# A change to a kernel

A Trainium2 kernel in raw Bass. Each change is traced through the code before it is run; then its result is given, and at the end why.

## The inputs

From the reference program:

~~~python
D_MODEL = 1024
BATCH = 1
SEQ = 256
DEPTH = 1
HEAD_DIM = 64
N_HEADS = D_MODEL // HEAD_DIM
N_FOX_HEADS = N_HEADS // 2
N_SB_HEADS = N_HEADS - N_FOX_HEADS
FOX_WIDTH = N_FOX_HEADS * HEAD_DIM
SB_WIDTH = N_SB_HEADS * HEAD_DIM
MIX_WIDTH = FOX_WIDTH + SB_WIDTH
IN_COLS = 3 * FOX_WIDTH + N_FOX_HEADS + 3 * SB_WIDTH
D_FF = ((8 * D_MODEL // 3 + 127) // 128) * 128
CONV_WIDTH = 3
BLOCK_Q = 128
EPS = 1e-6
DEPTH_2 = 2
N_MIXERS = 2
N_HEADS_2 = 8
HEAD_DIM_2 = D_MODEL // N_HEADS_2
ATTN_WIDTH = N_HEADS_2 * HEAD_DIM_2
BLOCK = 256
TOPK_BLOCKS = 3
QUERY_CHUNK = 32
D_FF_2 = int(math.ceil((8 * D_MODEL / 3) / 256) * 256)
N_ATTN_LAYERS = (DEPTH_2 + 1) // 2
N_CONV_LAYERS = DEPTH_2 // 2
_drawn_inputs = setup_inputs
def setup_inputs(seed=0):
    out = dict(first_inputs(seed))
    for name, value in second_inputs(seed + 1).items():
        if name != "x":
            out[name + "_2"] = value
    return out
def setup_inputs(seed=0):
    import zlib
    import numpy as np
    out = dict(_drawn_inputs(seed))
    spreads = {}
    factors = {'conv_b': 4.444, 'norm_mix_2': 4.657, 'norm_ffn_2': 6.76, 'q_gain_2': 8.0, 'k_gain_2': 8.0}
    for name, (base, spread) in spreads.items():
        noise = np.random.default_rng([zlib.crc32(name.encode()), seed]).standard_normal(out[name].shape)
        drawn = base * np.exp(spread * noise) if base else spread * noise
        out[name] = __import__('jax').numpy.asarray(drawn.astype(out[name].dtype))
    for name, factor in factors.items():
        out[name] = (out[name] * factor).astype(out[name].dtype)
    return out
~~~

## The kernel

This version passes the check below. Parts that the changes do not touch are left out, as marked.

~~~python
from contextlib import ExitStack
import concourse.bass as bass
from concourse import mybir
F32 = mybir.dt.float32
F32R = mybir.dt.float32r
ACT = mybir.ActivationFunctionType
ALU = mybir.AluOpType
AX = mybir.AxisListType
P = 128
T = 256
D = 1024
KT = D // P
# ... lines 13 to 25 left out
ADA = 24
ADA_W = 2048
# ... lines 28 to 54 left out
PIECES = ((0, 0, 15), (0, 16, 31), (0, 32, 47), (1, 0, 15), (1, 16, 31), (1, 32, 39), (1, 40, 47))
def at(const, step, i):
    return const if i is None else i * step + const
def heads_at(plan, c, h):
    return [head for head, slot in enumerate(plan) if slot == (c, h)]
def cols(const, step, i, size):
    return slice(const, const + size) if i is None else bass.ds(i * step + const, size)
def model_kernel(nc, x, attn_norm_g, w_in, forget_bias, fox_out_g, sb_out_g, w_out, ffn_norm_g, w_up,
# ... lines 63 to 65 left out
    with ctx:
# ... lines 67 to 77 left out
        ada_acc = sb("ada_acc", [P, 3, ADA_W])
# ... lines 79 to 87 left out
        ones = sb("ones", [P, P])
# ... lines 89 to 96 left out
        before = sb("before", [P, 2, P])
# ... lines 98 to 165 left out
        x_tok = ada_acc[:, 0, :].rearrange("p (t n) -> p t n", n=D)
        gate_row, gate_diag = ada_acc[:, 1, 0:D], ada_acc[:, 1, D:2 * D].rearrange("p (k n) -> p k n", n=P)
        o_sb = ada_acc[:, 2, :].rearrange("p (t n) -> p t n", n=D)
        bank = [ctx.enter_context(nc.psum_tensor(f"bank{n}", [P, 512], F32)) for n in range(8)]
# ... lines 170 to 178 left out
        ada_red = sem("ada_red")
        mod_done = sem("mod_done")
# ... lines 181 to 239 left out
        qk_a = sem("qk_a")
# ... lines 241 to 289 left out
        def rows(a, k=None):
            a = a if k is None else a[:, k, :]
# ... lines 292 to 301 left out
        def _(sp):
# ... lines 303 to 332 left out
            for n, (_, col) in enumerate(order1):
# ... lines 334 to 341 left out
            for n, (_, col) in enumerate(order2):
# ... lines 343 to 347 left out
            for n, (_, col) in enumerate(order3):
# ... lines 349 to 359 left out
        def _(pool):
            pool.memset(ident[:], 0.0).then_inc(consts, 1)
            pool.memset(ones[:], 1.0).then_inc(consts, 1)
# ... lines 363 to 381 left out
            for l in range(2):
                for s in range(3):
# ... lines 384 to 386 left out
                    if l:
                        pool.wait_ge(ada_red, s + 1)
                        pool.memset(ada_acc[:, s, :], 0.0).then_inc(ada_zero, 1)
                    first = ADA * l + 8 * s
                    if first == 0:
                        for n in range(3):
                            pool.memset(ada_acc[:, n, :], 0.0).then_inc(ada_zero, 1)
# ... lines 394 to 398 left out
                        for n, (pad, value) in enumerate(((q_pad, 1.0), (k_fox, 0.0), (k_pad, 0.0))):
                            for half in range(2):
                                if n or half:
                                    pool.wait_ge(pad_set, 2 * n + half)
                                pool.memset(pad[64 * (1 - half):64 * (2 - half), half:8:2, :], value).then_inc(pad_set, 1)
                    with pool.Fori(int(first == 0), 4) as i:
                        for j in range(2):
                            pool.wait_ge(ada_used, at(first + j - 1, 2, i))
                            fetch(j, i)
        @block.scalar
        def _(act):
# ... lines 410 to 424 left out
            def norm(n, m=None, shift=None, late=None):
                if late is not None:
# ... lines 427 to 436 left out
                if m is None:
                    return
                for j in range(4):
                    act.wait_ge(hx_ready, 8 * m + 2 * j + 2)
                    if shift is None:
# ... lines 442 to 474 left out
            def down_layer(c0):
# ... lines 476 to 482 left out
                if c0 == DOWN1:
                    act.wait_ge(final_sq_r, 1)
                    for k in range(KT):
                        act.activation(both_gain[:, k, :], ones[:], ACT.Identity, bias=eps[:], scale=final_sq[:, k:k + 1]
# ... lines 487 to 636 left out
            def head_rms(n):
                a, y = (h_a[:], h_y[:]) if n % 2 == 0 else (q_rms[:, 0, :], q_rms[:, 1, :])
                act.wait_ge(qk_a, n + 1)
# ... lines 640 to 642 left out
            def attend2(c, half):
                for h in heads_at(VALUES2, c, half):
                    act.wait_ge(pv2_done, h + 1)
                    act.activation(ot_hi[:, h, :], bank[5 + h % 2][:, 0:T], ACT.Copy).then_inc(o2_hi, 1)
                for h in heads_at(PROBS2, c, half):
# ... lines 648 to 651 left out
                for h in heads_at(SCORES2, c, half):
# ... lines 653 to 692 left out
        def _(dve):
# ... lines 694 to 706 left out
            def ada(n, i=None):
                s, k = n % ADA // 8, n % 8
                if n % 8 == 0 or i is not None:
# ... lines 710 to 713 left out
                dve.scalar_tensor_tensor(ada_acc[:, s, :], ada_raw[:, n % 2, :], silu_c[:, cols(k, ada_step[0], i, 1)],
                                         ada_acc[:, s, :], ALU.mult, ALU.add).then_inc(ada_used, 1)
            ada_step = [4]
            def norm(n, gain, shift=None, late=None):
                if late is not None:
# ... lines 719 to 731 left out
                def rest(j):
                    dve.wait_ge(h_hi, 8 * hn[0] + 2 * j + 2)
                    pair = slice(2 * j, 2 * j + 2)
                    if shift is None:
# ... lines 736 to 771 left out
            def update(src, j, gate):
                pair = slice(2 * j, 2 * j + 2)
                if gate is None:
# ... lines 775 to 783 left out
            def gated_pair(c, pair, p, i, convolve):
                gate, val = bank[2 * (p % 2)], bank[2 * (p % 2) + 1]
                if convolve:
                    for half, (src, done) in enumerate(((gate, gate_conv), (val, val_conv))):
                        dve.wait_ge(cv_lin, at(4 * pair + 2 * half + 2, 8, i))
                        for tap in (1, 0):
                            lag = 2 - tap
                            for q in (2 * half, 2 * half + 1):
                                tile, base = V_TAP[tap]
                                f = half * FT + 2 * p + q % 2
# ... lines 794 to 806 left out
                if pair or i is not None:
# ... lines 808 to 813 left out
            def gated_layer(c0, pair0, straight, convolve, ada0=None):
                def step(c, pair, p, i, j=None):
                    split(c + 2, i)
                    split(c + 3, i)
                    if ada0 is not None and i is not None:
# ... lines 819 to 866 left out
            def modulation(piece):
                l, first, last = PIECES[piece]
                dve.wait_ge(ada_red, piece + 1)
                link(dve.tensor_tensor(mod[:, l, first:last + 1], bank[7][:, first:last + 1],
                                       vec[:, 3, 6 * KT * l + first:6 * KT * l + last + 1], ALU.add))
                dve.sem_inc(mod_done, 1)
                for n, (sc, g) in enumerate(((SC_M, V_MIX2), (SC_F, V_FFN2))):
                    if first <= sc <= last:
                        link(dve.scalar_tensor_tensor(gain2[:, 2 * l + n, :], mod[:, l, sc:sc + KT], 1.0,
                                                      vec[:, 0, g + KT * l:g + KT * (l + 1)], ALU.add, ALU.mult))
# ... lines 877 to 889 left out
            for n in range(4):
                first = KT if n == 0 else 0
                dve.wait_ge(v_turned, n + 1)
                dve.tensor_copy(vec[:, n, first:ROWS[n]], bank[V_BANKS[n]][:, first:ROWS[n]]).then_inc(vec_ready, 1)
# ... lines 894 to 902 left out
            def place(c):
# ... lines 904 to 912 left out
                else:
# ... lines 914 to 916 left out
                    for half in range(2):
                        rows = slice(64 * half, 64 * half + 64)
                        ins = dve.tensor_scalar(pad[rows, 4 * g + half:4 * g + 4:2, :], src[rows], scale, None, ALU.mult)
# ... lines 920 to 958 left out
                                            bank[6 + t][:].rearrange("p (h d) -> p h d", d=64),
                                            rinv[:, 0:8, t:t + 1].broadcast_to([P, 8, 64]), ALU.mult)
                ins.then_inc(o_fox, 1)
            def attend(c, h):
                for n in heads_at(PROBS1, c, h):
                    if n >= 8:
                        stick_sum(n - 8)
                for n in heads_at(SCORES1, c, h):
                    fox_shift(n) if n < 8 else stick_parts(n - 8)
                for n in heads_at(PROBS1, c, h):
                    if n >= 8:
                        stick_mask(n - 8)
            def output_mean(g):
                dve.wait_ge(oss_ready, g + 1)
                dve.tensor_scalar(small[:, g, 2:4], small[:, g, 0:2], -0.5 / 512, -0.5 * EPS, ALU.mult,
                                  ALU.add).then_inc(oms_ready, 1)
            def output_norm(g):
                dve.wait_ge(oy, g + 1)
                a, y, t4, r4 = small[:, g, 2:4], small[:, g, 6:8], small[:, 2 + g, 0:2], small[:, 2 + g, 2:4]
                link(dve.tensor_tensor(t4, y, y, ALU.mult))
                link(dve.tensor_tensor(t4, t4, a, ALU.mult))
                link(dve.scalar_tensor_tensor(r4, t4, 1.5, y, ALU.add, ALU.mult))
                for t in range(2):
                    o = o_tok[:, t, g * 512:(g + 1) * 512]
                    dve.tensor_scalar(o, o if g == 0 else bank[6 + t][:], r4[:, t:t + 1], None, ALU.mult).then_inc(on_ready, 1)
            def output_lo(g):
                for j in (2 * g, 2 * g + 1):
                    dve.wait_ge(ot1_hi, j + 1)
                    for k in (2 * j, 2 * j + 1):
                        hi, lo = (fox_hi, fox_lo) if g == 0 else (act_hi, act_lo)
                        ins = dve.scalar_tensor_tensor(lo[:, k, :], bank[2 + j][:, (k % 2) * T:(k % 2 + 1) * T],
                                                       vcol(0, V_FOX + k), hi[:, k, :].bitcast(F32), ALU.mult, ALU.subtract)
                    ins.then_inc(ot1_lo, 1)
            EARLY = ((1, 1), (4, 1), (7, 1), (10, 1), (11, 1))
            for c in range(14):
                for h in range(2):
                    if (c, h) == (0, 1):
                        dve.wait_ge(f_rows_done, 1)
                        dve.tensor_scalar(f_z, bank[2][0:8, 0:T], fbias[:], None, ALU.add).then_inc(f_z_ready, 1)
                    if (c, h) == (1, 0):
                        dve.wait_ge(f_act, 1)
                        link(dve.tensor_scalar(f_neg[:], bank[2][:, 0:16].rearrange("p (t n) -> p t n", n=8), -1.0, 0.0,
                                               ALU.mult, ALU.max))
                        dve.wait_ge(f_act, 3)
                        dve.tensor_tensor(nlf[:], f_neg[:], f_log[:], ALU.add).then_inc(nlf_ready, 1)
                    if (c, h) == (1, 1):
                        dve.wait_ge(cum_done, 1)
                        dve.tensor_copy(f_rows, bank[3][0:4, :]).then_inc(f_rows_ready, 1)
                        dve.tensor_scalar(f_cum[:], bank[2][:, 16:32].rearrange("p (t n) -> p t n", n=8), -1.0, None,
                                          ALU.mult).then_inc(cum_ready, 1)
                    if (c, h) in EARLY:
                        place(c)
                    if c < LAST:
                        split_unit(c + 2, h)
                    if (c, h) == (8, 1):
                        fox_outputs()
                    attend(c, h)
                    if c >= LAST:
                        split_unit(c + 2, h)
                    if h == 1 and c < 12 and (c, h) not in EARLY:
                        place(c)
                    if (c, h) == (9, 1):
                        output_mean(0)
                        output_norm(0)
                    if (c, h) == (10, 1):
                        output_lo(0)
                    if (c, h) in ADA_AT1:
                        ada(ADA_AT1.index((c, h)))
            output_mean(1)
            output_norm(1)
            output_lo(1)
            for n in range(len(ADA_AT1), 16):
                ada(n)
            add_up(OUT1)
            norm(1, lambda k: vcol(0, V_FFN + k), late=(UP1 + 1, 0))
            split_unit(UP1 + 1, 1)
            modulation(0)
            link(dve.tensor_tensor(both2[:], gain2[:, 0, :], vec[:, 0, V_FINAL:V_FINAL + KT], ALU.mult))
            gated_layer(UP1, 0, 1, True)
            down_layer(DOWN1, 16, None)
# ... lines 1039 to 1045 stand in the diff
                a, src = (h_a[:], bank[7][:]) if n % 2 == 0 else (q_rms[:, 0, :], bank[7][:, 0:4])
                dve.tensor_scalar(a, src, -0.5 / P, -0.5 * EPS, ALU.mult, ALU.add).then_inc(qk_a, 1)
            def head_norm(n):
                dve.wait_ge(qk_y, n + 1)
                a, y, t = (h_a[:], h_y[:], h_t[:]) if n % 2 == 0 else (q_rms[:, 0, :], q_rms[:, 1, :], q_rms[:, 2, :])
                link(dve.tensor_tensor(t, y, y, ALU.mult))
                link(dve.tensor_tensor(t, t, a, ALU.mult))
                if n % 2:
                    link(dve.scalar_tensor_tensor(q_rstd[:, n // 2, :], t, 1.5, y, ALU.add, ALU.mult))
                    dve.sem_inc(qk_norm, 1)
                else:
                    link(dve.scalar_tensor_tensor(t, t, 1.5, y, ALU.add, ALU.mult))
                    dst = k2[:, 2 * (n // 2):2 * (n // 2) + 2, :]
                    dve.scalar_tensor_tensor(dst, dst, qk_gain[:], t.rearrange("p (t n) -> p t n", n=T),
                                             ALU.mult, ALU.mult).then_inc(qk_norm, 1)
            def attend2(c, half):
                for h in heads_at(VALUES2, c, half):
                    dve.wait_ge(o2_hi, h + 1)
                    dve.tensor_tensor(ot_lo[:, h, :], bank[5 + h % 2][:, 0:T], ot_hi[:, h, :].bitcast(F32),
                                      ALU.subtract).then_inc(o2_lo, 1)
                for s in heads_at(SCORES2, c, half):
                    dve.wait_ge(s2_done, s + 1)
                    b = bank[2 + s % 2]
                    rq = [q_rstd[:, s // 2, 2 * (s % 2) + t:2 * (s % 2) + t + 1] for t in range(2)]
                    dve.scalar_tensor_tensor(logit2[:, s % 2, 0:P], b[:, 0:P], rq[0], causal[:, P:T], ALU.mult, ALU.add)
                    link(dve.scalar_tensor_tensor(logit2[:, s % 2, P:3 * P], b[:, P:3 * P], rq[1], causal[:],
                                                  ALU.mult, ALU.add))
                    dve.tensor_reduce(nmax[:, s, 0:1], logit2[:, s % 2, 0:P], AX.X, ALU.max, negate=True)
                    dve.tensor_reduce(nmax[:, s, 1:2], logit2[:, s % 2, P:3 * P], AX.X, ALU.max,
                                      negate=True).then_inc(m2_ready, 1)
            def weights2(s):
                dve.wait_ge(e2_ready, s + 1)
                link(dve.reciprocal(rinv[:, s, :], rowsum[:, s, :]))
                for t, (lo, hi) in enumerate(((0, P), (P, 3 * P))):
                    ins = dve.tensor_scalar(prob2[:, s % 2, lo:hi], prob2[:, s % 2, lo:hi], rinv[:, s, t:t + 1], None,
                                            ALU.mult)
                ins.then_inc(p2_ready, 1)
            for c in range(14):
                for h in range(2):
                    if h == 1 and c - 1 in QK_AT:
                        head_norm(QK_AT.index(c - 1))
                    split_unit(QKV + c + 2, h)
                    if h == 0 and c - 1 in QK_AT:
                        head_mean(QK_AT.index(c - 1))
                    if h == 1 and c in V_AT:
                        n = V_AT.index(c)
                        dve.wait_ge(unit_done, 2 * (QKV + c) + 2)
                        dve.tensor_copy(v2[:, :, CW * n:CW * (n + 1)], bank[c % 2][:].rearrange("p (t n) -> p t n", n=T)
                                        ).then_inc(v2_ready, 1)
                    attend2(c, h)
                    if 2 <= c < 6:
                        final_residual(2 * (c - 2) + h)
                    if (c, h) in ADA_AT2:
# ... lines 1099 to 1104 stand in the diff
            modulation(3)
            gated_layer(UP2, PAIRS, 3, False, ADA + 8)
            down_layer(DOWN2, ADA + 16, lambda k: mod[:, 0, G_F + k:G_F + k + 1])
            norm(4, lambda k: gain2[:, 2, k:k + 1], shift=lambda k: mod[:, 1, SH_M + k:SH_M + k + 1], late=(IN3 + 1, 0))
            split_unit(IN3 + 1, 1)
            modulation(4)
            for c in range(12):
                split(IN3 + c + 2)
                g = c // 3
                src = bank[c % 2][:].rearrange("p (t n) -> p t n", n=T)
                dve.wait_ge(unit_done, 2 * (IN3 + c) + 2)
                if c % 3 == 0:
                    link(dve.tensor_copy(cgate, src))
                    dve.sem_inc(proj_free, 1)
                elif c % 3 == 1:
                    dve.tensor_tensor(cu, src, cgate, ALU.mult).then_inc(cu_ready, 1)
                    dve.wait_ge(cu_ready, g + 1)
                    dve.sem_inc(proj_free, 1)
                    for tap in (1, 0):
                        lag = 2 - tap
                        for t in range(2):
                            if tap == 1:
                                dve.wait_ge(sc_lin, 2 * g + t + 1)
                            else:
                                dve.wait_ge(sc_tap, 4 * g + t + 1)
                            dve.scalar_tensor_tensor(short[:, t, lag:T], cu[:, t, 0:T - lag],
                                                     vcol(0, V_CONV2 + KT * tap + 2 * g + t), short[:, t, lag:T],
                                                     ALU.mult, ALU.add).then_inc(sc_tap, 1)
                else:
                    dve.wait_ge(sc_tap, 4 * g + 4)
                    dve.tensor_tensor(bprod, src, short, ALU.mult).then_inc(sc_out, 1)
                    dve.wait_ge(sc_out, g + 1)
                    dve.sem_inc(proj_free, 1)
                    dve.wait_ge(sc_hi, g + 1)
                    pair = slice(2 * g, 2 * g + 2)
                    dve.tensor_tensor(ot_lo[:, pair, :], bprod, ot_hi[:, pair, :].bitcast(F32),
                                      ALU.subtract).then_inc(sc_lo, 1)
            split(OUT3 + 2)
            split(OUT3 + 3)
            add_up(OUT3, lambda k: mod[:, 1, G_M + k:G_M + k + 1])
            modulation(5)
            norm(5, lambda k: gain2[:, 3, k:k + 1], shift=lambda k: mod[:, 1, SH_F + k:SH_F + k + 1], late=(UP3 + 1, 0))
            split_unit(UP3 + 1, 1)
            modulation(6)
            gated_layer(UP3, 2 * PAIRS, 1, False)
            down_layer(DOWN3, None, None)
        @block.tensor
        def _(pe):
            def products(dst, a_hi, a_lo, b_hi, b_lo, start, stop):
                pe.matmul(dst, a_hi, b_hi, start=start, stop=False, skip_group_check=True)
                pe.matmul(dst, a_hi, b_lo, start=False, stop=False, skip_group_check=True)
                return pe.matmul(dst, a_lo, b_hi, start=False, stop=stop, skip_group_check=True)
            def half_chunk(c, h, dst, src_hi, src_lo, i=None, operand=None, moving=False):
                u = 2 * c + h
                pe.wait_ge(lo_ready, at(u + 1, 8, i))
                whi, wlo = unit(w_hi, u), unit(w_lo, u)
                if operand is not None:
                    arriving(u, h, dst, src_hi, src_lo, operand)
                    return
                for k in range(4 * h, 4 * h + 4):
                    for t in range(2):
                        o = dst[:, t * T:(t + 1) * T]
                        first, last = k == 0 and t == 0, k == KT - 1
                        if moving:
                            w = slice((k % 4) * CW, (k % 4 + 1) * CW)
                            tok = slice(t * P, (t + 1) * P)
                            ins = products(o, src_hi[:, k, tok], src_lo[:, k, tok], whi[:, w], wlo[:, w], first, last)
                        else:
                            w = slice((k % 4) * CW + t * P, (k % 4) * CW + (t + 1) * P)
                            ins = products(o, whi[:, w], wlo[:, w], src_hi[:, k, :], src_lo[:, k, :], first, last)
                ins.then_inc(unit_done, 1)
            def arriving(u, h, dst, src_hi, src_lo, operand):
                for j in (2 * h, 2 * h + 1):
                    tiles = [(k, t, slice((k % 4) * CW + t * P, (k % 4) * CW + (t + 1) * P)) for k in (2 * j, 2 * j + 1)
                             for t in range(2)]
                    pe.wait_ge(h_hi, 8 * operand + 2 * j + 2)
                    for k, t, w in tiles:
                        o = dst[:, t * T:(t + 1) * T]
                        pe.matmul(o, unit(w_hi, u)[:, w], src_hi[:, k, :], start=k == 0 and t == 0, stop=False,
                                  skip_group_check=True)
# ... lines 1185 to 1193 left out
            def output_chunk(c0, n, h, k_hi, k_lo, ready=None):
# ... lines 1195 to 1199 left out
                for outputs in (range(4),) if n < 3 else (range(2), range(2, 4)):
                    for r in tiles:
                        k = 4 * (n // 2) + 2 * h + r
                        if ready is not None and outputs[0] == 0:
# ... lines 1204 to 1215 left out
            def square_sums(n):
                if n == 2:
                    pe.wait_ge(both_ready, KT)
                for j in range(4):
                    pe.wait_ge(sq_ready, 4 * n + j + 1)
                    for k in (2 * j, 2 * j + 1):
                        w = both_gain[:, k, :] if n == 2 else ones[:]
                        ins = pe.matmul(bank[SUM_BANK[n]][:, 0:T], w, scr[:, k, :], start=k == 0, stop=k == KT - 1)
                ins.then_inc(ss_ready, 1)
            def final_sums():
                for j in range(4):
                    for k in (2 * j, 2 * j + 1):
                        ins = pe.matmul(bank[FINAL_BANK][:, 0:T], ones[:], scr[:, k, :], start=k == 0, stop=k == KT - 1)
                    ins.then_inc(final_ss, 1)
            def gated_layer(c0, pair0, straight, norm_no):
                def step(c, pair, p, i, operand=None):
                    if pair > 1 or i is not None:
                        pe.wait_ge(prod_ready, at(pair - 1, 2, i))
                    chunk(c, bank[2 * (p % 2)], act_hi, act_lo, i, operand)
                    chunk(c + 1, bank[2 * (p % 2) + 1], act_hi, act_lo, i)
                for p in range(straight):
                    step(c0 + 2 * p, pair0 + p, p, None, norm_no if p == 0 else None)
                with pe.Fori(0, (PAIRS - straight) // 2) as i:
                    for j in range(2):
                        p = straight + j
                        step(c0 + 2 * p, pair0 + p, p, i)
            def down_layer(c0, pair0):
                def rows(d, i=None):
                    pe.wait_ge(hid_lo_r, at(pair0 + d + 1, 4, i))
                    for h in range(2):
                        u = 2 * (c0 + d) + h
                        pe.wait_ge(lo_ready, at(u + 1, 8, i))
                        kt = 2 * d + h
                        for o in range(KT):
                            w = slice(o * P, (o + 1) * P)
                            ins = products(bank[4 + o // 2][:, (o % 2) * T:(o % 2 + 1) * T], unit(w_hi, u)[:, w],
                                           unit(w_lo, u)[:, w], hid_hi[:, cols(kt, 8, i, 1), :], hid_lo[:, cols(kt, 8, i, 1), :],
                                           kt == 0 and o % 2 == 0, False)
                        ins.then_inc(unit_done, 1)
                rows(0)
                rows(1)
                with pe.Fori(0, 2) as i:
                    for j in range(4):
                        rows(2 + j, i)
                pe.wait_ge(hid_lo_r, pair0 + 11)
                pe.wait_ge(lo_ready, 2 * (c0 + 11))
                for j in range(4):
                    for h in range(2):
                        u, kt = 2 * (c0 + 10) + h, 20 + h
                        for o in (2 * j, 2 * j + 1):
                            w = slice(o * P, (o + 1) * P)
                            ins = products(bank[4 + j][:, (o % 2) * T:(o % 2 + 1) * T], unit(w_hi, u)[:, w],
                                           unit(w_lo, u)[:, w], hid_hi[:, kt, :], hid_lo[:, kt, :], False, h == 1)
                        if j == 3:
                            ins.then_inc(unit_done, 1)
                    if j < 3:
                        ins.then_inc(bank_done, 1)
            def down_tokens(c0, pair0):
                def half_products(kt, u, j, first, last):
                    t, g = j // 2, slice(j % 2 * 512, (j % 2 + 1) * 512)
                    tok = slice(t * P, (t + 1) * P)
                    return products(bank[4 + j][:, :], hid_hi[:, kt, tok], hid_lo[:, kt, tok], unit(w_hi, u)[:, g],
                                    unit(w_lo, u)[:, g], first, last)
                def rows(d):
                    pe.wait_ge(hid_lo_r, pair0 + d + 1)
                    for h in range(2):
                        u = 2 * (c0 + d) + h
                        pe.wait_ge(lo_ready, u + 1)
                        for j in range(4):
                            ins = half_products(2 * d + h, u, j, (d, h) == (0, 0), False)
                        ins.then_inc(unit_done, 1)
                rows(0)
                residual_turn(0)
                rows(1)
                residual_turn(1)
                rows(2)
                gate_rows()
                for d in range(3, 10):
                    rows(d)
                pe.wait_ge(hid_lo_r, pair0 + 11)
                pe.wait_ge(lo_ready, 2 * (c0 + 11))
                for j in range(4):
                    for h in range(2):
                        ins = half_products(20 + h, 2 * (c0 + 10) + h, j, False, h == 1)
                        if j == 3:
                            ins.then_inc(unit_done, 1)
                    if j < 3:
                        ins.then_inc(bank_done, 1)
            def residual_turn(t):
                pe.wait_ge(prod_ready, 3 * PAIRS - 1 + t)
                for g in range(2):
                    for n in range(4):
                        ins = pe.transpose(bank[2 * (1 - t) + g][:, n * P:(n + 1) * P],
                                           res[:, 4 * g + n, t * P:(t + 1) * P], ident[:])
                    ins.then_inc(x_tok_turned, 1)
            def gate_rows():
                pe.wait_ge(diag_ready, KT)
                pe.wait_ge(x_tok_ready, 2)
# ... lines 1314 to 1328 stand in the diff
                for n in range(4):
                    k, t = 2 * j + n // 2, n % 2
                    ins = pe.transpose(bank[X_BANKS[j]][:, n * P:(n + 1) * P], x_in[:, t, k * P:(k + 1) * P], ident[:])
                ins.then_inc(x_turned, 1)
            pe.wait_ge(g_landed, 16)
            pe.transpose(bank[4][:, 0:KT], v_in[0:KT, 0, :], ident[0:KT, 0:KT]).then_inc(g_turned, 1)
            square_sums(0)
            pe.wait_ge(v_landed, 16 * len(vectors))
            pe.wait_ge(g_ready, 1)
            for n in range(4):
                pe.transpose(bank[V_BANKS[n]][:, 0:ROWS[n]], v_in[0:ROWS[n], n, :], ident[0:ROWS[n], 0:ROWS[n]]
                             ).then_inc(v_turned, 1)
            def forget_rows():
                pe.wait_ge(wf_ready, 2)
                for k in range(KT):
                    pe.wait_ge(h_lo, k // 2 + 1)
                    ins = products(bank[2][0:8, 0:T], wf_hi[:, k, :], wf_lo[:, k, :], act_hi[:, k, :], act_lo[:, k, :],
                                   k == 0, k == KT - 1)
                ins.then_inc(f_rows_done, 1)
            def forget_logits():
                pe.wait_ge(f_z_ready, 1)
                for t in range(2):
                    ins = pe.transpose(bank[2][:, 8 * t:8 * t + 8], f_z[:, t * P:(t + 1) * P], ident[0:8, 0:8])
                ins.then_inc(f_done, 1)
            def forget_sums():
                pe.wait_ge(nlf_ready, 1)
                pe.wait_ge(consts, 14)
                for n in range(2):
                    o = n * T
                    pe.matmul(bank[3][0:4, o:o + T], nlf[:, 0, n:8:2], upto[:], start=True, stop=False,
                              skip_group_check=True)
                    pe.matmul(bank[3][0:4, o + P:o + T], nlf[:, 1, n:8:2], upto[:, 0:P], start=False, stop=True,
                              skip_group_check=True)
                pe.matmul(bank[2][:, 16:24], upto[:, 0:P], nlf[:, 0, :], start=True, stop=True, skip_group_check=True)
                pe.matmul(bank[2][:, 24:32], ones[:], nlf[:, 0, :], start=False, stop=False, skip_group_check=True)
                pe.matmul(bank[2][:, 24:32], upto[:, 0:P], nlf[:, 1, :], start=False, stop=True,
                          skip_group_check=True).then_inc(cum_done, 1)
            def fox_scores(h):
                s = bank[2 + h % 2]
                if h >= 2:
                    pe.wait_ge(shift_ready, h - 1)
                k = k_fox[:, h, :]
                pe.matmul(s[:, 0:P], q_pad[:, h, 0:P], k[:, 0:P], start=True, stop=True)
                pe.matmul(s[:, P:3 * P], q_pad[:, h, P:T], k, start=True, stop=True).then_inc(score_done, 1)
            def fox_turn(h):
                pe.wait_ge(p_ready, h + 1)
                if h >= 2:
                    pe.wait_ge(pt_ready, h - 1)
                for n in range(3):
                    ins = pe.transpose(bank[4 + h % 2][:, n * P:(n + 1) * P], prob[:, h % 2, n * P:(n + 1) * P], ident[:])
                ins.then_inc(turn_done, 1)
            def stick_scores(h):
                z = bank[2 + h % 2]
                if h < 2:
                    pe.wait_ge(shift_ready, 7 + h)
                else:
                    pe.wait_ge(t_ready, h - 1)
                if h >= 4:
                    pe.wait_ge(ot1_lo, min(h - 3, 2))
                q = q_sb[:, h // 2, :]
                pe.matmul(z[:, 0:T], k_pad[:, h, 0:P], q, start=True, stop=True)
                pe.matmul(z[:, T:3 * P], k_pad[:, h, P:T], q[:, P:T], start=True, stop=True).then_inc(score_done, 1)
            def stick_sums(h):
                a = bank[4 + h % 2]
                m = sb_t[:, h % 2, :]
                pe.wait_ge(t_ready, h + 1)
                if h < 2:
                    pe.wait_ge(pt_ready, 7 + h)
                else:
                    pe.wait_ge(w_ready, h - 1)
                pe.matmul(a[:, 0:T], later[:], m[:, 0:T], start=True, stop=False, skip_group_check=True)
                pe.matmul(a[:, P:T], minus[:], m[:, T:3 * P], start=False, stop=True, skip_group_check=True)
                pe.matmul(a[:, T:3 * P], later[:], m[:, T:3 * P], start=False, stop=True,
                          skip_group_check=True).then_inc(turn_done, 1)
            def weighted_values(h):
                pe.wait_ge(pt_ready, h + 1)
                if h == 8:
                    pe.wait_ge(o_fox, 1)
                d = slice(64 * (h % 8), 64 * (h % 8) + 64)
                v = [v_tok[:, n, 64 * h:64 * h + 64] for n in range(2)]
                p = prob_t[:, h % 2, :] if h < 8 else sb_b[:, h % 2, :]
                pe.matmul(bank[6][:, d], p[:, 0:P], v[0], start=True, stop=True)
                pe.matmul(bank[7][:, d], p[:, P:T], v[0], start=True, stop=False)
                pe.matmul(bank[7][:, d], p[:, T:3 * P], v[1], start=False, stop=True).then_inc(pv_done, 1)
            def attend(c, half):
                for h in heads_at(VALUES1, c, half):
                    if h % 4 == 0:
                        pe.wait_ge(proj_free, 3 * (h // 4) + 3)
                    if PROBS1[h] != (c, half):
                        weighted_values(h)
                for h in heads_at(SCORES1, c, half):
                    if h == 0:
                        pe.wait_ge(cum_ready, 1)
                    if h % 4 == 0:
                        pe.wait_ge(proj_free, 3 * (h // 4) + 2)
                    if h in (0, 4):
                        pe.wait_ge(f_moved[h // 4], 64)
                    fox_scores(h) if h < 8 else stick_scores(h - 8)
                for h in heads_at(PROBS1, c, half):
                    fox_turn(h) if h < 8 else stick_sums(h - 8)
                    if VALUES1[h] == (c, half):
                        weighted_values(h)
            def output_turn(g):
                for j in (2 * g, 2 * g + 1):
                    if g == 0:
                        pe.wait_ge(t_ready, 3 + j)
                    else:
                        pe.wait_ge(w_ready, 5 + j)
                    for n in range(4):
                        k, t = 2 * j + n // 2, n % 2
                        pe.wait_ge(on_ready, 2 * g + t + 1)
                        ins = pe.transpose(bank[2 + j][:, n * P:(n + 1) * P], o_tok[:, t, k * P:(k + 1) * P], ident[:])
                    ins.then_inc(ot_turned, 1)
            def out1_chunk(n, h):
                if (n, h) == (0, 0):
                    pe.wait_ge(proj_free, 12)
                if (n, h) == (1, 0):
                    pe.wait_ge(t_ready, 8)
                output_chunk(OUT1, n, h, lambda k: (fox_hi if k < 4 else act_hi)[:, k, :],
                             lambda k: (fox_lo if k < 4 else act_lo)[:, k, :],
                             lambda k: pe.wait_ge(ot1_lo, k // 2 + 1))
            for c in range(14):
                if 2 <= c < 12:
                    pe.wait_ge(proj_free, c - 1)
                for h in range(2):
                    if c < 12:
                        half_chunk(c, h, bank[c % 2], act_hi, act_lo, operand=0 if c == 0 else None,
                                   moving=order1[c][0][1] == "v")
                    else:
                        out1_chunk(c - 12, h)
                    if (c, h) == (0, 0):
                        forget_rows()
                    if (c, h) == (0, 1):
                        forget_logits()
                    if (c, h) == (1, 0):
                        forget_sums()
                    attend(c, h)
                    if (c, h) == (10, 0):
                        output_turn(0)
            output_turn(1)
            for n in (2, 3):
                for h in range(2):
                    out1_chunk(n, h)
            square_sums(1)
            mod_sums(0)
            gated_layer(UP1, 0, 1, 1)
            down_layer(DOWN1, 0)
# ... lines 1476 to 1482 stand in the diff
                    pe.wait_ge(qk_a, n)
                else:
                    pe.wait_ge(mod_done, 3)
                if n % 2 == 0:
                    ins = pe.matmul(bank[7][:], ones[:], h_sq[:], start=True, stop=True)
                else:
                    for m in range(4):
                        ins = pe.matmul(bank[7][:, m:m + 1], h_sq[:, m * P:(m + 1) * P], ones[:, 0:1], start=True, stop=True)
                ins.then_inc(qk_ss, 1)
            def attend2(c, half):
                for s in heads_at(SCORES2, c, half):
                    b = bank[2 + s % 2]
                    pe.wait_ge(qk_norm, 2 * (s // 2) + 2)
                    if s >= 2:
# ... lines 1497 to 1502 stand in the diff
                        pe.wait_ge(pt2_ready, h)
                    for n in range(3):
                        ins = pe.transpose(bank[4][:, n * P:(n + 1) * P], prob2[:, h % 2, n * P:(n + 1) * P], ident[:])
                    ins.then_inc(t2_done, 1)
                for h in heads_at(VALUES2, c, half):
                    pe.wait_ge(pt2_ready, h + 1)
                    if h >= 2:
                        pe.wait_ge(o2_lo, h - 1)
                    if h % 2 == 0:
                        pe.wait_ge(v2_ready, h // 2 + 1)
                    o = bank[5 + h % 2]
                    v = [v2[:, n, P * h:P * h + P] for n in range(2)]
                    pt = prob2_t[:, h % 2, :]
                    pe.matmul(o[:, 0:T], v[0], pt[:, 0:T], start=True, stop=False, skip_group_check=True)
                    pe.matmul(o[:, P:T], v[1], pt[:, T:3 * P], start=False, stop=True,
# ... lines 1518 to 1523 stand in the diff
                output_chunk(OUT2, n, h, lambda k: ot_hi[:, k, :], lambda k: ot_lo[:, k, :],
                             lambda k: pe.wait_ge(o2_lo, k + 1))
            for c in range(16):
                if 2 <= c < 12:
                    if c - 2 in QK_AT:
                        pe.wait_ge(qk_sq, QK_AT.index(c - 2) + 1)
                    else:
                        pe.wait_ge(v2_ready, V_AT.index(c - 2) + 1)
                for h in range(2):
                    if c < 12:
                        half_chunk(QKV + c, h, bank[c % 2], act_hi, act_lo, operand=2 if c == 0 else None,
                                   moving=c in V_AT)
                    else:
                        out2_chunk(c - 12, h)
                    if h == 0 and c - 1 in QK_AT:
                        head_sums(QK_AT.index(c - 1))
                    attend2(c, h)
            square_sums(3)
            mod_sums(3)
            gated_layer(UP2, PAIRS, 3, 3)
            down_layer(DOWN2, PAIRS)
            square_sums(4)
            mod_sums(4)
            for c in range(12):
                if c >= 2:
                    pe.wait_ge(proj_free, 12 + c - 1)
                chunk(IN3 + c, bank[c % 2], act_hi, act_lo, operand=4 if c == 0 else None)
            for n in range(4):
                for h in range(2):
                    output_chunk(OUT3, n, h, lambda k: ot_hi[:, k, :], lambda k: ot_lo[:, k, :],
                                 lambda k: pe.wait_ge(sc_lo, k // 2 + 1) if k % 2 == 0 else None)
# ... lines 1555 to 1560 stand in the diff
          "conv_b", "w_down", "final_norm_g", "c_2", "w_ada_2", "b_ada_2", "norm_mix_2", "norm_ffn_2", "w_qkv_2",
          "w_o_2", "q_gain_2", "k_gain_2", "w_in_2", "conv_w_2", "w_out_2", "w_gate_up_2", "w_down_2"]
def kernel(**inputs):
    import numpy as np
    import concourse.bacc as bacc
    from concourse.bass_utils import run_bass_kernel_spmd
    nc = bacc.Bacc("TRN2", target_bir_lowering=False, num_devices=1)
    arrays, args = {}, []
    for name in INPUTS:
        a = np.ascontiguousarray(inputs[name])
        arrays[f"in_{name}"] = a
        args.append(nc.dram_tensor(f"in_{name}", a.shape, mybir.dt.from_np(a.dtype), kind="ExternalInput").ap())
    args.append(nc.dram_tensor("out", (1, T, D), F32, kind="ExternalOutput").ap())
    model_kernel(nc, *args)
    return run_bass_kernel_spmd(nc, [arrays], core_ids=[0]).results[0]["out"]
~~~

## The check

Each version is built for the chip and then run in the instruction-level simulator with its race detector on. The run must end, and the outputs must be finite and agree with the reference within bounds. A version can fail by a data race, a semaphore race, a deadlock, NaN or inf, wrong values, a read of memory that it has not written, or a refusal by the build. The simulator fills memory that was never written with NaN and refuses most reads of bytes that still belong to an earlier tile.

## Change 1, to the kernel above

~~~diff
--- before.py
+++ after.py
@@ -1039,7 +1039,6 @@
             norm(2, lambda k: both2[:, k:k + 1], shift=lambda k: mod[:, 0, SH_M + k:SH_M + k + 1], late=(QKV + 1, 0))
             split_unit(QKV + 1, 1)
             modulation(1)
-            modulation(2)
             final_scale()
             def head_mean(n):
                 dve.wait_ge(qk_ss, n + 1)
@@ -1099,6 +1098,7 @@
                         ada(ADA + ADA_AT2.index((c, h)))
                     for s in heads_at(SCORES2, c, h):
                         weights2(s)
+            modulation(2)
             add_up(OUT2, lambda k: mod[:, 0, G_M + k:G_M + k + 1])
             norm(3, lambda k: gain2[:, 1, k:k + 1], shift=lambda k: mod[:, 0, SH_F + k:SH_F + k + 1], late=(UP2 + 1, 0))
             split_unit(UP2 + 1, 1)
@@ -1314,15 +1314,20 @@
                 for g in range(2):
                     pe.matmul(bank[2 + g][:, :], ones[:], gate_diag[:, 4 * g:4 * g + 4, :], start=True, stop=True
                               ).then_inc(gate_spread, 1)
-            def mod_sums(piece):
+            def mod_sums(piece, begin=None, end=None):
                 l, first, last = PIECES[piece]
+                begin, end = first if begin is None else begin, last if end is None else end
                 pe.wait_ge(ada_used, ADA * l + 8 * (last // 16 + 1))
                 if piece:
                     pe.wait_ge(mod_done, piece)
-                for m in range(first, last + 1):
-                    ins = pe.matmul(bank[7][:, m:m + 1], ada_acc[:, m // 16, m % 16 * P:(m % 16 + 1) * P], ones[:, 0:1],
+                for m in range(begin, end + 1):
+                    ins = pe.matmul(bank[7][:, m:m + P], ada_acc[:, m // 16, m % 16 * P:(m % 16 + 1) * P], ones[:],
                                     start=True, stop=True)
-                ins.then_inc(ada_red, 1)
+                if end == last:
+                    ins.then_inc(ada_red, 1)
+            def idle_turns(n, spare):
+                for _ in range(n):
+                    pe.matmul(bank[spare][:, 0:P], ones[:], ones[:], start=True, stop=True)
             pe.wait_ge(consts, 9)
             pe.wait_ge(x_landed, 32)
             for j in range(4):
@@ -1476,7 +1481,6 @@
             square_sums(2)
             final_sums()
             mod_sums(1)
-            mod_sums(2)
             def head_sums(n):
                 pe.wait_ge(qk_sq, n + 1)
                 if n:
@@ -1497,6 +1501,11 @@
                         pe.wait_ge(m2_ready, s - 1)
                     pe.matmul(b[:, 0:P], q2[:, s, 0:P], k2[:, s, 0:P], start=True, stop=True)
                     pe.matmul(b[:, P:3 * P], q2[:, s, P:T], k2[:, s, :], start=True, stop=True).then_inc(s2_done, 1)
+                if (c, half) == (11, 0):
+                    pe.wait_ge(qk_a, 8)
+                    mod_sums(2, 32, 37)
+                if (c, half) == (11, 1):
+                    mod_sums(2, 38, 41)
                 for h in heads_at(PROBS2, c, half):
                     pe.wait_ge(p2_ready, h + 1)
                     if h:
@@ -1518,6 +1527,7 @@
                               skip_group_check=True).then_inc(pv2_done, 1)
             def out2_chunk(n, h):
                 if (n, h) == (0, 0):
+                    mod_sums(2, 42, 47)
                     pe.wait_ge(v2_ready, 4)
                 if (n, h) == (1, 0):
                     pe.wait_ge(m2_ready, 8)
@@ -1555,6 +1565,7 @@
             mod_sums(5)
             square_sums(5)
             mod_sums(6)
+            idle_turns(8, 5)
             gated_layer(UP3, 2 * PAIRS, 1, 5)
             down_tokens(DOWN3, 2 * PAIRS)
 INPUTS = ["x", "attn_norm_g", "w_in", "forget_bias", "fox_out_g", "sb_out_g", "w_out", "ffn_norm_g", "w_up", "conv_w",
~~~

### Trace

1. The diff by hunk.
 - DVE, before `final_scale()`: `modulation(2)` removed, and with it its wait `ada_red >= 3` and its `dve.sem_inc(mod_done, 1)`.
 - DVE, after the 14-trip attention loop: `modulation(2)` inserted before `add_up(OUT2, ...)`.
 - PE `mod_sums`: optional `begin`/`end`; output widened from `bank[7][:, m:m + 1]` to `bank[7][:, m:m + P]`, moving operand from `ones[:, 0:1]` to `ones[:]`; `ada_red` incremented only when `end == last`. New `idle_turns(n, spare)`, writing `bank[spare][:, 0:P]`.
 - PE, after `final_sums()`: `mod_sums(2)` removed.
 - PE `attend2`: at (11, 0) a wait `qk_a >= 8` and `mod_sums(2, 32, 37)`; at (11, 1) `mod_sums(2, 38, 41)`.
 - PE `out2_chunk(0, 0)`: `mod_sums(2, 42, 47)`.
 - PE, before the last `gated_layer`: `idle_turns(8, 5)`, on bank 5.

2. Widened sums, values. Does a 128-column write spoil a neighbour's result? In piece 0, m runs 0 to 15. m = 0 writes columns 0..127, m = 1 writes 1..128, m = 15 writes 15..142. Column m is last written by trip m, since later trips begin at m + 1. With `ones[:]` every output column holds the same partition sum that one column gave. Each trip has `start=True`, so it overwrites; the Trainium skill's PSUM page says the flag clears bits over the bank and leaves other data alone, and that matmuls complete in program order. Columns 0..15 come out as before.

3. Widened sums, bounds and legality. The largest m is 47, ending at column 174, inside the 512 of the bank. `ada_acc` and `ones` are fp32 in SBUF, `ones` is `[P, P]` and is set by the Pool memset; the stationary block is 128 by 128. These operands suit TensorE.

4. Widened sums, other users of bank 7. Does anything live in columns 48..174 while the sums run? For piece 0, `square_sums(1)` goes ahead on PE and depends on the residual update, and the old version already rewrote columns 0..15 of the same bank there. The next printed writer is `down_layer(DOWN1, 0)`, which waits `hid_lo_r`, produced after DVE has passed `modulation(0)`. For piece 1, `mod_done >= 1` says that DVE has read piece 0. No printed line keeps live data in columns 48..174 at those two points.

5. Split increments. `mod_sums(2, 32, 37)` and `(2, 38, 41)` end below 47, so neither touches `ada_red`; `(2, 42, 47)` does. The count remains one per piece. Each call waits `ada_used >= 24` and `mod_done >= 2`, both met by `down_layer(DOWN1, 16, None)` and `modulation(1)` on DVE.

6. The moved `modulation(2)`. It was the third increment of `mod_done`. Who waits for 3? In PE `head_sums`, which the diff shows only at its head and leaves as it was:
 - `pe.wait_ge(qk_sq, n + 1)`
 - `if n:` then `pe.wait_ge(qk_a, n)`
 - `else:` then `pe.wait_ge(mod_done, 3)`.
 The other is `mod_sums(3)`, with piece 3, after the loop. So the call with n = 0 still asks for a third modulation before it writes bank 7.

7. Count of `mod_done` when PE reaches `head_sums(0)`. DVE runs `modulation(0)` before `gated_layer(UP1, ...)`, giving 1, and `modulation(1)` before `final_scale()`, giving 2. In the new order the next `modulation` call stands after `for c in range(14)`. Each call has one printed `dve.sem_inc(mod_done, 1)`, which agrees with `mod_sums` waiting `mod_done >= piece`. The value is 2.

8. Can DVE get from 2 to 3 without PE? DVE enters its loop. At h = 0 with `c - 1 in QK_AT` it calls `head_mean(QK_AT.index(c - 1))`, and for index 0 that is `dve.wait_ge(qk_ss, 1)`. `qk_ss` is incremented by `ins.then_inc(qk_ss, 1)` at the end of `head_sums(0)`, behind the wait for `mod_done >= 3`. DVE is in order: `modulation(2)` cannot be reached until the loop ends, and the loop contains this wait.

9. Can something outside the pair release it? `QK_AT` itself is among the lines left out, but `qk_norm` waits up to 8 in `attend2` and `qk_a >= 8` in the new code show that eight such calls occur in the loop. `head_norm(0)` on DVE comes after `head_mean(0)`. The ACT `head_rms(0)` waits `qk_a >= 1`, which `head_mean(0)` gives. Neither increments `mod_done` in print.

10. A second link in the same cycle: `modulation(2)` also waits `ada_red >= piece + 1`, that is 3. That comes from `mod_sums(2, 42, 47)` in `out2_chunk(0, 0)`, at c = 12 on PE. PE is stopped at `head_sums(0)`, many trips earlier. So even the producer of the data for `modulation(2)` stands behind the wait.

11. Pool. Its memset of `ada_acc[:, 2, :]` for l = 1 waits `ada_red >= 3`, so those bytes are not cleared before piece 2 is summed. Its earlier slices wait only 1 and 2, both reached. This adds no earlier failure.

12. The new pieces in `attend2` at (11, 0) and (11, 1), and the one in `out2_chunk`. Would they meet the head sums in bank 7? `qk_a >= 8` says that DVE has read the eighth head sum. That ordering would hold, but the place is not reached.

13. `idle_turns(8, 5)` writes bank 5 columns 0..127 after `square_sums(5)`, which follows the residual update from OUT3. The lines for `SUM_BANK` are left out, so whether bank 5 also holds a sum is not settled here. It lies far beyond the stop.

14. Weighing. The widened sums hold up for pieces 0 and 1, and nothing printed before `head_sums(0)` races. At `head_sums(0)` PE waits for `mod_done >= 3` with the value at 2, DVE waits for `qk_ss >= 1` from that same PE call, and the third increment stands after DVE's loop. This cycle exists on every schedule and precedes all the other new accesses. The forecast is a hang.

Verdict before the run: it deadlocks (chance of passing: 3 in 100).

### Result

The version deadlocked.

~~~text
DeadlockException: Deadlock detected!
simulate(): machine quiescent with 52 timeline(s) still parked — deadlock:
  core 0 I-1372: parked on SemWait { wait: SyncWait { sync_type: semaphore, id: 175, ant_name: Some("qk_a"), wait_mode: sem_ge_imm, wait_value: Some(1), wait_reg: None }, receive_overhead_ns: 8 }
  core 0 I-217: parked on SemWait { wait: SyncWait { sync_type: semaphore, id: 105, ant_name: Some("lo_ready"), wait_mode: sem_ge_imm, wait_value: Some(106), wait_reg: None }, receive_overhead_ns: 0 }
  core 0 I-2957: parked on SemWait { wait: SyncWait { sync_type: semaphore, id: 174, ant_name: Some("qk_ss"), wait_mode: sem_ge_imm, wait_value: Some(1), wait_reg: None }, receive_overhead_ns: 7 }
[cut]
~~~

## Trying a fix

Steps 6 to 8 hold: `qk_ss` >= 1 is `head_mean(0)` on DVE, and `qk_a` >= 1 is `head_rms(0)` on ACT behind it. The message is cut before PE's wait. `head_sums(0)` must ask only for `modulation(1)`, the last earlier read of bank 7: count 2.

~~~diff
--- before.py
+++ after.py
@@ -1487,5 +1487,5 @@
                     pe.wait_ge(qk_a, n)
                 else:
-                    pe.wait_ge(mod_done, 3)
+                    pe.wait_ge(mod_done, 2)
                 if n % 2 == 0:
                     ins = pe.matmul(bank[7][:], ones[:], h_sq[:], start=True, stop=True)
~~~

Count 2 comes before DVE's loop and still keeps bank 7 until piece 1 is read. Piece 2 then waits for `qk_a` >= 8, and `modulation(2)` stands before the next piece. Two risks rest on left-out lines: a `QK_AT` entry of 11 would deadlock the wait at (11, 0), and `SUM_BANK[5]` equal to 5 would make `idle_turns(8, 5)` race. The spacing of the printed waits makes the first unlikely; the second stays open. Chance of passing: 77 in 100.

The patched version passed the check.

The run confirms that count 2 ends the hang; the patched version was not run on a chip. The pass also rules out a `QK_AT` entry of 11. It does not prove each hunk alone, the widened sums and `idle_turns(8, 5)` included. The patch cures the fault, adds no order and gives up no part of the change. "The last earlier read of bank 7" guessed at left-out lines: `FINAL_BANK` and `SUM_BANK` are not shown.

## Why change 1 failed

The rule is from the code: a semaphore wait is met only by increments that can happen before it. While `modulation(2)` stood before `final_scale()`, DVE gave the third increment before its first wait on `qk_ss`, so the count of 3 was safe. After the move that increment stands behind the wait for `qk_ss`, and the increment of `qk_ss` stands behind the wait for a `mod_done` of 3 in `head_sums(0)`. A chip would hang as well, since the Trainium skill's page on debugging hangs names unsatisfiable semaphore waits as a cause.

The trace in hindsight. The forecast of a hang was right, and steps 6 to 8 decided it; they hold. Step 9 leaned on the left-out `QK_AT` and on ACT lines that are not printed, and step 13 left `SUM_BANK` open. The patched version keeps the widened sums, the split piece 2 and `idle_turns(8, 5)`, so the doubts about bank 7 and bank 5 did not trouble the check.

To carry over. When a block that increments a counting semaphore is moved later on its engine, recount the value at every wait on that semaphore on the other engines, and see whether the moved block itself depends on what those waits hold back.
